# A change to a kernel

A Trainium2 kernel in raw Bass. Each change is traced through the code before it is run; then its result is given, and at the end why.

## The inputs

From the reference program:

~~~python
D_MODEL = 1024
BATCH = 1
SEQ = 512
DEPTH = 2
F32 = jnp.float32
EPS = 1e-6
D_MIX = 2 * D_MODEL
GROUP_WIDTH = D_MIX // 4
CONV_WIDTH = 4
CHUNK = 64
GDN_HEADS = 4
GDN_DK = 128
GDN_DV = GROUP_WIDTH // GDN_HEADS
HGRN_HEADS = 4
HGRN_DK = 128
HGRN_DV = GROUP_WIDTH // HGRN_HEADS
LRU_WIDTH = GROUP_WIDTH
LRU_BLOCKS = 4
LRU_BLOCK_W = LRU_WIDTH // LRU_BLOCKS
LRU_C = 8.0
GLA_HEADS = 4
GLA_DK = 64
GLA_DV = GROUP_WIDTH // GLA_HEADS
GLA_GATE_RANK = 16
GLA_GATE_TAU = 16.0
PEER_HEADS = 8
PEER_NKEYS = 128
PEER_EXPERTS = PEER_NKEYS * PEER_NKEYS
PEER_QDIM = 256
PEER_TOPK = 16
PEER_TOKEN_BLOCK = 128
IN_SIZES = (
    GDN_HEADS * GDN_DK, GDN_HEADS * GDN_DK, GDN_HEADS * GDN_DV, GDN_HEADS * GDN_DV, GDN_HEADS, GDN_HEADS,
    HGRN_HEADS * HGRN_DK, HGRN_HEADS * HGRN_DK, HGRN_HEADS * HGRN_DV, HGRN_HEADS * HGRN_DV,
    LRU_WIDTH, LRU_WIDTH,
    GLA_HEADS * GLA_DK, GLA_HEADS * GLA_DK, GLA_HEADS * GLA_DV, GLA_HEADS * GLA_DV, GLA_GATE_RANK,
)
~~~

The reference program's inputs, by name, type and shape:

~~~text
x: float32 [1, 512, 1024]
norm_mix: float32 [2, 1024]
norm_ffn: float32 [2, 1024]
norm_final: float32 [1024]
w_in: float32 [2, 1024, 6680]
w_out: float32 [2, 2048, 1024]
gdn_conv_w: float32 [2, 4, 1536]
gdn_a_log: float32 [2, 4]
gdn_dt_bias: float32 [2, 4]
gdn_norm: float32 [2, 128]
hgrn_lb_logits: float32 [2, 512]
hgrn_norm: float32 [2, 128]
lru_conv_w: float32 [2, 4, 512]
lru_conv_b: float32 [2, 512]
lru_w_a: float32 [2, 4, 128, 128]
lru_b_a: float32 [2, 512]
lru_w_x: float32 [2, 4, 128, 128]
lru_b_x: float32 [2, 512]
lru_lambda: float32 [2, 512]
gla_w_gate: float32 [2, 16, 256]
gla_b_gate: float32 [2, 256]
gla_norm: float32 [2, 128]
peer_w_q: float32 [2, 1024, 2048]
peer_sub_keys: float32 [2, 8, 2, 128, 128]
peer_u: float32 [2, 16384, 1024]
peer_v: float32 [2, 16384, 1024]
~~~

## The kernel

This version passes the check below. Parts that the changes do not touch are left out, as marked.

~~~python
from contextlib import ExitStack
import numpy as np
# ... lines 3 to 8 stand in the diff
ALU = mybir.AluOpType
ACT = mybir.ActivationFunctionType
AX = mybir.AxisListType
P = 128
T = 512
D = 1024
L = 2
KC = D // P
C = P
NC = T // C
# ... lines 19 to 21 left out
PH, NK, TK = 8, 128, 16
LEVELS = [1 << n for n in range(7)]
BIG = -3.0e38
LN_FLOOR = 2.0 ** -63
XT, HT, RING, YT = 0, 8, 16, 24
NPAGES = 101
RING_SLOTS = 4
C_IN, C_X, C_R, C_I, C_A, SMALL = 89, 67, 71, 75, 79, 83
A_IN, A_Q, A_K, A_V, A_ROWG, A_ROWB, A_EXPG = 40, 53, 57, 61, 65, 66, 67
A_DEC, A_ATT, A_X, A_XT, A_MS, A_R, A_P, A_KD, A_BV, A_S, A_VN = 71, 75, 40, 44, 48, 52, 67, 79, 83, 87, 88
# ... lines 32 to 42 stand in the diff
                  ("conv_c", 16), ("conv_cb", 4), ("b_a", 4), ("b_x", 4), ("lam", 4), ("gla_b", 2), ("lb", 8),
                  ("a_log", 1), ("dt", 1), ("norm_final", 8)):
# ... lines 45 to 47 left out
N_IN = 44 + 8
N_STREAM = N_IN + 16 + 16 + NK
class Tally:
    def __init__(self, eng):
        self.eng, self.put, self.got = eng, {}, {}
    def tell(self, ins, sem):
        ins.then_inc(sem, 1)
        self.put[sem] = self.put.get(sem, 0) + 1
    def done(self, ins, sem):
        self.tell(ins, sem)
        self.eng.wait_ge(sem, self.put[sem])
    def take(self, sem, n=1):
        self.got[sem] = self.got.get(sem, 0) + n
        self.eng.wait_ge(sem, self.got[sem])
def build_program(nc, x, wstream, pcol, small, wgate, skeys, vexp, const_f, const_m, out):
    with ExitStack() as ctx:
        def sb(name, shape, dt=F32):
            return ctx.enter_context(nc.sbuf_tensor(name, shape, dt))
        sems = {}
# ... lines 67 to 73 stand in the diff
        pc = sb("pc", [P, NPC])
# ... lines 75 to 84 stand in the diff
        ident = cf[:, 0:P]
        iota = cf[:, P:2 * P]
# ... lines 87 to 93 left out
        x_loaded, c_loaded, p_loaded, small_loaded, sk_loaded = map(sem, ("x_loaded", "c_loaded", "p_loaded", "small_loaded", "sk_loaded"))
        ring_loaded = [sem(f"ring_loaded{s}") for s in range(RING_SLOTS)]
        v_loaded, out_stored = sem("v_loaded"), sem("out_stored")
        act_step, dve_step, pool_step = sem("act_step"), sem("dve_step"), sem("pool_step")
        x_ready, sq_ready, norm_sum, norm_root, h_ready = map(sem, ("x_ready", "sq_ready", "norm_sum", "norm_root", "h_ready"))
        block_done, evac_done = sem("block_done"), sem("evac_done")
        par_act, par_dve, ones_ready = sem("par_act"), sem("par_dve"), sem("ones_ready")
        tm_done, tm_evac = sem("tm_done"), sem("tm_evac")
        xc_ready, cgate_done, cgate_evac, loga_ready, cexp_ready, cm_ready, csqrt_ready, c_done = map(
            sem, ("xc_ready", "cgate_done", "cgate_evac", "loga_ready", "cexp_ready", "cm_ready", "csqrt_ready", "c_done"))
        aconv_ready, silu_ready, rows_raw, rows_done = map(sem, ("aconv_ready", "silu_ready", "rows_raw", "rows_done"))
        asq_ready, asum_done, aroot_ready, qk_ready = map(sem, ("asq_ready", "asum_done", "aroot_ready", "qk_ready"))
        sp_in, sp_ln = sem("sp_in"), sem("sp_ln")
        bc_done, bc_used, expg_ready, col_done, dec_in, dec_exp, dec_ready = map(
            sem, ("bc_done", "bc_used", "expg_ready", "col_done", "dec_in", "dec_exp", "dec_ready"))
        prod_done, prod_used, tr_done, tr_used = map(sem, ("prod_done", "prod_used", "tr_done", "tr_used"))
        amat_ready, lev_masked, lev_p, lev_pc, lev_d, lev_x = map(sem, ("amat_ready", "lev_masked", "lev_p", "lev_pc", "lev_d", "lev_x"))
        rs_done, r_ready, vn_done, vn_ready, o_done, o_used, s_done, s_ready = map(
            sem, ("rs_done", "r_ready", "vn_done", "vn_ready", "o_done", "o_used", "s_done", "s_ready"))
        osq_ready, osum_done, oroot_ready, y_ready = map(sem, ("osq_ready", "osum_done", "oroot_ready", "y_ready"))
        la_sig, la_lnin, la_ln, la_b, la_diff, la_e, la_q, la_k, la_att, la_used = map(
            sem, ("la_sig", "la_lnin", "la_ln", "la_b", "la_diff", "la_e", "la_q", "la_k", "la_att", "la_used"))
        la_ready, dk_clear, dgate_done = sem("la_ready"), sem("dk_clear"), sem("dgate_done")
# ... lines 117 to 135 stand in the diff
            sp.dma_start(pg(XT, KC), x).then_inc(x_loaded, 16)
            sp.dma_start(cf[:, :], const_f).then_inc(c_loaded, 16)
            sp.dma_start(cm[:, :], const_m).then_inc(c_loaded, 16)
            for l in range(L):
                if l:
                    sp.wait_ge(acc_done, 4 + l * NK // GRP * 8)
                sp.dma_start(pc[:, :], pcol[l]).then_inc(p_loaded, 16)
                sp.dma_start(wg[64:80, :], wgate[l]).then_inc(p_loaded, 16)
                sp.dma_start(pg(SMALL, 4)[:, 0:1792], small[l]).then_inc(small_loaded, 16)
                base = l * N_STREAM
                for n in range(N_IN + 32):
# ... lines 147 to 168 stand in the diff
        JOBS = 45 + 16
        @block.tensor
        def _(pe):
# ... lines 172 to 174 left out
            def norm():
                t.take(sq_ready, 2)
                for k in range(KC):
# ... lines 178 to 185 left out
            def next_slot():
                s = nblk[0] % RING_SLOTS
                pe.wait_ge(ring_loaded[s], 16 * (nblk[0] // RING_SLOTS + 1))
                nblk[0] += 1
                return s
            def project(n):
                for _ in range(n):
                    b, s = bank(), next_slot()
                    for k in range(KC):
                        ins = pe.matmul(ps[:, b, :], slot(s)[:, k, :], hT[:, k, :], start=k == 0, stop=k == KC - 1)
# ... lines 196 to 202 stand in the diff
            def project_tokens():
                for q in range(4):
                    s = next_slot()
                    for k in range(2):
                        for c in range(NC):
                            ins = pe.matmul(ps[:, 2 + c, :], hT[:, 2 * q + k, c * C:(c + 1) * C], slot(s, T)[:, k, :],
                                            start=q == 0 and k == 0, stop=q == 3 and k == 1)
# ... lines 210 to 216 stand in the diff
                        t.take(cgate_evac)
                    pe.matmul(ps[:, 6, :], sw[:, g, :], pg(C_X + g), start=True, stop=True)
                    t.tell(pe.matmul(ps[:, 7, :], sw[:, 4 + g, :], pg(C_X + g), start=True, stop=True), cgate_done)
                t.take(cgate_evac)
            def level_systems(b):
                return [(b, c) for c in range(NC)]
            def transposes(src, use):
                for b in range(NH):
                    for c in range(NC):
# ... lines 226 to 228 left out
            def group_a():
                qT, kT, vT = pg3(A_Q, NH), pg3(A_K, NH), pg3(A_V, NH)
                for m in range(8):
                    t.take(asq_ready)
                    ins = pe.matmul(ps[:, 6 + m % 2, :], ones[:, :], pg(A_X + m), start=True, stop=True)
                    t.tell(ins, asum_done)
                    if m >= 1:
                        t.take(aroot_ready)
# ... lines 237 to 247 stand in the diff
                for rhs in (qT, kT):
                    for h in range(NH):
                        for c in range(NC):
                            ins = pe.matmul(ps[:, 2 + h, c * C:(c + 1) * C], kT[:, h, c * C:(c + 1) * C], rhs[:, h, c * C:(c + 1) * C], start=True, stop=True)
                        t.tell(ins, prod_done)
                    t.take(prod_used, 4)
# ... lines 254 to 260 stand in the diff
                for n in range(7):
                    for b in range(NH):
                        t.take(lev_masked)
                        for c in range(NC):
                            q = slice(c * C, (c + 1) * C)
                            ins = pe.matmul(ps[:, 2 + b, q], MS[:, b, q], X[:, b, q], start=True, stop=True)
                        t.tell(ins, lev_p)
# ... lines 268 to 339 left out
            def out_projection():
                t.take(y_ready, 4)
                for m in range(8):
                    if m >= 2:
                        t.take(op_used)
                    for half in range(2):
# ... lines 346 to 349 left out
                        ins.then_inc(block_done, 1)
                t.take(op_used, 2)
            def router(l):
# ... lines 353 to 356 left out
                for tile in range(NC):
                    if tile:
                        t.take(sc_evac)
                    for hp in range(16):
                        ins = pe.matmul(ps[:, 2 + hp // 4, (hp % 4) * P:(hp % 4 + 1) * P], qT[:, hp, tile * C:(tile + 1) * C], sk[:, hp, :], start=True, stop=True)
                    t.tell(ins, sc_done)
                t.take(sc_evac)
                for tile in range(NC):
                    t.take(sel_ready)
                    if tile:
                        t.take(selt_evac)
                    for k in range(3):
# ... lines 369 to 408 stand in the diff
                project(16)
                pe.wait_ge(small_loaded, 16 * (l + 1))
# ... lines 411 to 422 left out
                head_norm()
                out_projection()
# ... lines 425 to 433 stand in the diff
        def _(act):
            t = Tally(act)
            def f(out_, in_, func, sem_=None, **kw):
                t.done(act.activation(out_, in_, func, **kw), sem_ or act_step)
            def norm(l, first, scale=1.0 / D):
                if first and l == 0:
                    act.wait_ge(x_loaded, 16)
                elif first:
                    act.wait_ge(acc_done, 4 + l * n_grp * 8)
# ... lines 443 to 483 left out
            def linear(f_page, k_page, b_page, n_level_signals):
# ... lines 485 to 490 left out
                for h in range(NH):
                    t.take(tr_done)
                    f(pg(L_KD + h), ps[:, 2 + h, :], ACT.Copy, tr_used)
# ... lines 494 to 501 stand in the diff
                c_in = pg3(C_IN, 4, T + 3)
                evacs(4, lambda m, src: f(c_in[:, m, 3:T + 3], src, ACT.Copy, evac_done))
                evacs(4, lambda m, src: f(pg(YT + 8 + m), src, ACT.Gelu_apprx_tanh, evac_done))
                a_in = pg3(A_IN, 12, T + 3)
                evacs(12, lambda m, src: f(a_in[:, m, 3:T + 3], src, ACT.Copy, evac_done))
                evacs(4, lambda m, src: f(pg(YT + m), src, ACT.Silu, evac_done))
# ... lines 508 to 514 stand in the diff
                for g in range(4):
                    t.take(cgate_done)
# ... lines 517 to 525 left out
                for m in range(12):
# ... lines 527 to 529 left out
                    src = ps[:, jobs[0] % 2, :]
# ... lines 531 to 566 left out
                for m in range(2):
                    t.take(block_done)
                    src = ps[:, jobs[0] % 2, :]
# ... lines 570 to 572 left out
                for m in range(2):
                    t.take(block_done)
                    src = ps[:, jobs[0] % 2, :]
                    jobs[0] += 1
                    f(pg(D_K + 2 * m)[0:64], src[0:64], ACT.Copy)
                    f(pg(D_K + 2 * m + 1)[64:128], src[64:128], ACT.Copy, evac_done)
                evacs(4, lambda m, src: f(pg(YT + 12 + m), src, ACT.Silu, evac_done))
# ... lines 580 to 585 left out
                f(pg(B_F, 4), pg(B_F, 4), ACT.Ln, la_ln)
# ... lines 587 to 592 stand in the diff
                    t.take(sc_done)
                    if tile:
                        t.take(sc_used)
                    f(pg(R_SC, 4), ps[:, 2:6, :], ACT.Copy, sc_evac)
                scores(0)
                for tile in range(NC):
                    if tile + 1 < NC:
                        scores(tile + 1)
                    t.take(best_ready)
                    best = pg(R_SM + 3)[:, 0:P]
                    f(best, best, ACT.Exp, best_exp)
                t.take(sc_used)
# ... lines 605 to 626 stand in the diff
        def _(dve):
            t = Tally(dve)
            mul, add, sub = ALU.mult, ALU.add, ALU.subtract
            def v(ins, sem_=None):
                t.done(ins, sem_ or dve_step)
# ... lines 632 to 642 left out
            def conv(src, w, dst, bias, sem_):
# ... lines 644 to 647 left out
                for k in range(1, 4):
                    stt(dst, src[:, k:k + T], w(k), dst, mul, add, sem_ if k == 3 else None)
# ... lines 650 to 679 left out
            def linear(q, k, v_):
                tt_mask = ident.unsqueeze(1).broadcast_to([P, NC, C])
                v(dve.memset(pg(L_S), 0.0), la_ready)
                for n in range(9):
                    if n:
                        s2 = 2 * LEVELS[min(n, 7) - 1]
                        at = s2 // 2 - 1 if n < 8 else C - 1
# ... lines 687 to 695 left out
                    for h in range(NH):
                        t.take(la_att)
                        dst = pg3(L_ATT, NH)[:, h, :].rearrange("p (c t) -> p c t", t=C)
                        src = ps[:, 2 + h, :].rearrange("p (c t) -> p c t", t=C)
                        if n == 0:
                            tt(dst, src, tt_mask, mul, la_used)
                        else:
                            v(dve.copy_predicated(dst, m_level(n - 1).bitcast(U16).unsqueeze(1).broadcast_to([P, NC, C]), src), la_used)
                t.take(la_k)
                v(dve.memset(pg(L_S), 0.0), s_ready)
                for c in range(NC):
                    state_update(pg3(L_S, NH, C), lambda h, c: pg3(L_B, NH)[:, h, (c + 1) * C - 1:(c + 1) * C], c)
            def scan_chunks(dst, src, data0):
                for c in range(NC):
                    q = slice(c * C, (c + 1) * C)
# ... lines 711 to 717 stand in the diff
                top_f = m1[:, 0:256]
                best_s = m1[:, 256:384].rearrange("p (h k) -> p h k", k=TK)
                best_u = m1[:, 384:512].bitcast(U32)
# ... lines 721 to 737 stand in the diff
                    tt(pg(R_CAND, 4).rearrange("p (h a b) -> p h a b", a=TK, b=TK),
# ... lines 739 to 746 stand in the diff
                    for k in range(2):
# ... lines 748 to 750 left out
                        tt(eq3, iota[:, 0:TK].unsqueeze(1).broadcast_to([P, P, TK]), rank_f[k].unsqueeze(2).broadcast_to([P, P, TK]), ALU.is_equal)
                        tt(eq4, eq4, tf4[:, :, k, :].unsqueeze(2).broadcast_to([P, PH, TK, TK]), mul)
                        v(dve.tensor_reduce(sel[:, k * P:(k + 1) * P], eq3, AX.X, add))
                    t.take(best_exp)
                    e3 = e.rearrange("p (h k) -> p h k", k=TK)
# ... lines 756 to 795 stand in the diff
                a_in, c_in = pg3(A_IN, 12, T + 3), pg3(C_IN, 4, T + 3)
# ... lines 797 to 805 left out
                for m in range(12):
                    if m == 4:
# ... lines 808 to 818 left out
                        tt(pg(YT + 8, 4), pg(YT + 8, 4), pg(C_X, 4), mul, y_ready)
# ... lines 820 to 826 stand in the diff
                for c in range(NC):
                    q = slice(c * C, (c + 1) * C)
                    v(dve.tensor_tensor_scan(row_g[:, q], ones[0:4, :], row_t[:, q], 0.0, mul, add), rows_done if c == NC - 1 else None)
# ... lines 830 to 840 left out
                last = ps[:, 2:6, C - 1:T:C]
# ... lines 842 to 888 left out
                for h in range(NH):
                    scan_chunks(pg(L_B + h), pg(D_F + h // 2), ones[:, :])
                linear(D_Q, D_K, D_V)
                head_norm(L_O, 12, "gla_norm")
                for m in range(8):
                    dve.wait_ge(block_done, l * N_STREAM + N_IN + 2 * m + 2)
                    tt(pg(XT + m), pg(XT + m), ps[:, 6 + m % 2, :], add, op_used)
# ... lines 896 to 903 stand in the diff
            t = Tally(pool)
            pool.wait_ge(c_loaded, 32)
            def linear(k):
                for n in range(1, 9):
                    t.take(la_e)
                    t.take(la_att, NH)
                    t.done(pool.tensor_tensor(pg(L_KS, 4), pg(k, 4), pg(L_E, 4), ALU.mult), la_k)
            for l in range(L):
                t.take(amat_ready)
                for n in range(7):
                    for b in range(NH):
                        if n:
                            t.take(lev_p)
                        t.done(pool.tensor_tensor(pg(A_MS + b).rearrange("p (c t) -> p c t", t=C),
                                                  pg(A_DEC + b).rearrange("p (c t) -> p c t", t=C),
                                                  m_level(n).unsqueeze(1).broadcast_to([P, NC, C]), ALU.mult), lev_masked)
# ... lines 920 to 925 stand in the diff
    masks = [(j // (2 * s) == i // (2 * s)) & (j // s % 2 == 0) & (i // s % 2 == 1) for s in LEVELS] + [i >= j]
    return f, np.concatenate(masks, 1).astype(mybir.dt.np(BF16))
def lay_out(a):
# ... lines 929 to 934 left out
    for l in range(L):
# ... lines 936 to 960 left out
        for k in range(L):
            at = PC["lb"][0] + 4 * k
# ... lines 963 to 984 left out
~~~

## The check

Each version is built for the chip and then run in the instruction-level simulator with its race detector on. The run must end, and the outputs must be finite and agree with the reference within bounds. A version can fail by a data race, a semaphore race, a deadlock, NaN or inf, wrong values, a read of memory that it has not written, or a refusal by the build. The simulator fills memory that was never written with NaN and refuses most reads of bytes that still belong to an earlier tile.

## Change 1, to the kernel above

~~~diff
--- before.py
+++ after.py
@@ -3,6 +3,7 @@
 import concourse.bass as bass
 from concourse import mybir
 F32 = mybir.dt.float32
+F32R = mybir.dt.float32r
 BF16 = mybir.dt.bfloat16
 U16 = mybir.dt.uint16
 U32 = mybir.dt.uint32
@@ -32,11 +33,14 @@
 LB_K, L_B, L_E, L_QS, L_KS, L_ATT, L_KD, L_O, L_S = 40, 44, 48, 53, 57, 61, 67, 71, 66
 B_Q, B_F, B_V = 89, 93, 97
 D_Q, D_K, D_F, D_V = 75, 79, 83, 85
-R_Q, R_SK, R_SC, R_TMP, R_CAND, R_EQ, R_SM, R_SEL = 24, 40, 44, 48, 49, 53, 57, 61
-V_BUF, GELU, IJW, G_BUF = 24, 32, 34, 37
-OH_B, OH_A = 24, 28
-CHUNK_I = 64
+R_Q, R_SK, R_SC, R_CAND, R_EQ, R_SM, R_SEL, R_TMP = 24, 40, 44, 48, 52, 56, 60, 64
+G_RING, V_RAW, GELU, IJW = 8, 24, 32, 34
+OH_B, OH_A, STAGE = 40, 44, 48
+SPLIT = 40
+S_UHI, S_ULO, S_VHI, S_VLO, S_CHI, S_CLO, S_HHI, S_HLO = 0, 8, 16, 24, 32, 36, 43, 51
+UNIT = 4
 GRP = 4
+NG = 64
 PC = {}
 _at = 0
 for _name, _n in (("norm_mix", 8), ("norm_ffn", 8), ("conv_a", 48), ("gdn_norm", 1), ("hgrn_norm", 1), ("gla_norm", 1),
@@ -67,7 +71,10 @@
         def sem(name):
             sems[name] = ctx.enter_context(nc.semaphore(name))
             return sems[name]
-        arena = sb("arena", [P, NPAGES * T])
+        front = sb("front", [P, SPLIT * T])
+        with nc.sbuf_tensor("back", [P, (NPAGES - SPLIT) * T], F32) as back:
+            pass
+        halves = sb("halves", [P, (NPAGES - SPLIT) * T], F32R)
         cf = sb("cf", [P, 2 * P])
         cm = sb("cm", [P, 8 * P], BF16)
         ones = sb("ones", [P, P])
@@ -75,10 +82,16 @@
         wg = sb("wg", [80, 2 * P])
         cols = sb("cols", [P, 96])
         ps = ctx.enter_context(nc.psum_tensor("ps", [P, 8, T], F32))
+        def mem(lo, hi, parts=slice(0, P)):
+            at = SPLIT * T
+            assert hi <= at or lo >= at
+            return front[parts, lo:hi] if hi <= at else back[parts, lo - at:hi - at]
         def pg(a, n=1):
-            return arena[:, a * T:(a + n) * T]
+            return mem(a * T, (a + n) * T)
         def pg3(a, n, w=T):
-            return arena[:, a * T:a * T + n * w].rearrange("p (n t) -> p n t", t=w)
+            return mem(a * T, a * T + n * w).rearrange("p (n t) -> p n t", t=w)
+        def hf(a, n=1):
+            return halves[:, a * T:(a + n) * T]
         def par(name, k=0, n=1):
             o = PC[name][0] + k
             return pc[:, o:o + n]
@@ -117,19 +130,24 @@
         op_done, op_used = sem("op_done"), sem("op_used")
         wq_evac, sc_done, sc_evac, sc_used, best_ready, best_exp, sel_ready, selt_done, selt_evac = map(
             sem, ("wq_evac", "sc_done", "sc_evac", "sc_used", "best_ready", "best_exp", "sel_ready", "selt_done", "selt_evac"))
-        hot_ready, outer_done, gate_stored = sem("hot_ready"), sem("outer_done"), sem("gate_stored")
-        act_done, gelu_ready, coef_ready, mix_done, acc_done = map(sem, ("act_done", "gelu_ready", "coef_ready", "mix_done", "acc_done"))
-        lowrank = arena[64:80, A_ROWG * T:(A_ROWG + 1) * T]
+        hot_ready, outer_done, gate_staged = sem("hot_ready"), sem("outer_done"), sem("gate_staged")
+        gate_stored = [sem(f"gate_stored{k}") for k in range(2)]
+        gate_loaded, h_hi, h_split = sem("gate_loaded"), sem("h_hi"), sem("h_split")
+        u_hi, u_split, v_hi, v_split, c_ready, c_hi = map(sem, ("u_hi", "u_split", "v_hi", "v_split", "c_ready", "c_hi"))
+        gelu_ready, coef_ready, mix_done, acc_done = map(sem, ("gelu_ready", "coef_ready", "mix_done", "acc_done"))
+        gates_dram = nc.dram_tensor("gates_dram", (L, T // NG, P, NK * NG), F32, kind="Internal").ap()
+        lowrank = mem(A_ROWG * T, (A_ROWG + 1) * T, slice(64, 80))
         block = ctx.enter_context(nc.Block())
         yT = pg3(YT, NM)
         hT = pg3(HT, KC)
         xT = pg3(XT, KC)
         n_grp = NK // GRP
-        g_chunk = CHUNK_I // GRP
+        n_gran = T // NG
+        n_unit = T // UNIT
         def slot(s, w=P):
-            return arena[:, (RING + 2 * s) * T:(RING + 2 * s + 2) * T].rearrange("p (k m) -> p k m", m=w)
-        gates = pg3(G_BUF, CHUNK_I)
-        v_buf = arena[:, V_BUF * T:(V_BUF + 2 * GRP) * T].rearrange("p (b d) -> p b d", b=GRP)
+            return mem((RING + 2 * s) * T, (RING + 2 * s + 2) * T).rearrange("p (k m) -> p k m", m=w)
+        def stage(k):
+            return pg(STAGE + 16 * k, 16).rearrange("p (i n) -> p i n", n=NG)
         @block.sync
         def _(sp):
             t = Tally(sp)
@@ -147,22 +165,39 @@
                     k = base + n
                     if k >= RING_SLOTS:
                         sp.wait_ge(block_done, k - RING_SLOTS + 1)
-                    sp.dma_start(arena[:, (RING + 2 * (n % 4)) * T:(RING + 2 * (n % 4) + 2) * T], wstream[k]).then_inc(ring_loaded[n % 4], 16)
+                    sp.dma_start(mem((RING + 2 * (n % 4)) * T, (RING + 2 * (n % 4) + 2) * T), wstream[k]).then_inc(ring_loaded[n % 4], 16)
                     if n == N_IN + 16:
                         t.take(y_ready, 4)
                         sp.dma_start(pg(R_SK, 4), skeys[l]).then_inc(sk_loaded, 16)
-                k0 = base + N_IN + 32
-                for ch in range(NK // CHUNK_I):
-                    with sp.Fori(0, g_chunk) as g:
-                        for s in range(GRP):
-                            sp.wait_ge(block_done, g * GRP + (k0 + ch * CHUNK_I + s - RING_SLOTS + 1))
-                            sp.dma_start(arena[:, (RING + 2 * s) * T:(RING + 2 * s + 2) * T],
-                                         wstream[bass.ds(g * GRP + (k0 + ch * CHUNK_I + s), 1)].rearrange("a p n -> p (a n)")
-                                         ).then_inc(ring_loaded[s], 16)
-                        sp.wait_ge(mix_done, g * 8 + ((l * n_grp + ch * g_chunk) * 8 + 1))
-                        sp.wait_ge(gate_stored, (l * 2 + ch + 1) * (T // 8) + 2)
-                        sp.dma_start(v_buf, vexp[bass.ds(g + (l * n_grp + ch * g_chunk), 1)].rearrange("a b p d -> p (a b) d")
-                                     ).then_inc(v_loaded, 16)
+                for q in range(n_gran):
+                    sp.wait_ge(gate_staged, UNIT + l * n_unit + (q + 1) * NG // UNIT)
+                    sp.dma_start(gates_dram[l, q], pg(STAGE + 16 * (q % 2), 16)).then_inc(gate_stored[q % 2], 16)
+                def load_keys(g, waits):
+                    for s in range(GRP):
+                        waits(s)
+                        sp.dma_start(mem((RING + 2 * s) * T, (RING + 2 * s + 2) * T),
+                                     wstream[bass.ds(g * GRP + (base + N_IN + 32 + s), 1)].rearrange("a p n -> p (a n)")
+                                     ).then_inc(ring_loaded[s], 16)
+                def load_values(g):
+                    sp.dma_start(pg(V_RAW, 2 * GRP).rearrange("p (b d) -> p b d", b=GRP),
+                                 vexp[bass.ds(g + l * n_grp, 1)].rearrange("a b p d -> p (a b) d")).then_inc(v_loaded, 16)
+                def load_gates(g):
+                    src = gates_dram[l].rearrange("q j (i n) -> j i q n", n=NG)
+                    for b in range(GRP):
+                        sp.dma_start(pg(G_RING + b).rearrange("p (q n) -> p q n", n=NG),
+                                     src[:, bass.ds(g * GRP + b, 1)].rearrange("j a q n -> j (a q) n")).then_inc(gate_loaded, 16)
+                load_keys(0, lambda s: sp.wait_ge(block_done, base + N_IN + 32 + s - RING_SLOTS + 1))
+                load_values(0)
+                for k in range(2):
+                    sp.wait_ge(gate_stored[k], 16 * (n_gran // 2) * (l + 1))
+                sp.wait_ge(h_split, l + 1)
+                load_gates(0)
+                with sp.Fori(0, n_grp - 1) as g:
+                    load_keys(g + 1, lambda s: sp.wait_ge(u_split, g * GRP + (l * NK + s + 1)))
+                    sp.wait_ge(v_split, g * GRP + (l * NK + GRP))
+                    load_values(g + 1)
+                    sp.wait_ge(coef_ready, g * GRP + (l * NK + GRP))
+                    load_gates(g + 1)
             sp.wait_ge(h_ready, 2 * L + 1)
             sp.dma_start(out, pg(HT, KC)).then_inc(out_stored, 16)
             sp.wait_ge(out_stored, 16)
@@ -196,7 +231,7 @@
                     ins.then_inc(block_done, 1)
             def project_small():
                 b = bank()
-                sw = arena[:, SMALL * T:SMALL * T + 768].rearrange("p (k m) -> p k m", m=96)
+                sw = mem(SMALL * T, SMALL * T + 768).rearrange("p (k m) -> p k m", m=96)
                 for k in range(KC):
                     ins = pe.matmul(ps[0:96, b, :], sw[:, k, :], hT[:, k, :], start=k == 0, stop=k == KC - 1)
                 t.tell(ins, rows_raw)
@@ -210,7 +245,7 @@
                     ins.then_inc(block_done, 1)
                 t.take(tm_evac)
             def group_c():
-                sw = arena[:, SMALL * T + 768:SMALL * T + 1792].rearrange("p (g m) -> p g m", m=P)
+                sw = mem(SMALL * T + 768, SMALL * T + 1792).rearrange("p (g m) -> p g m", m=P)
                 for g in range(4):
                     t.take(xc_ready)
                     if g:
@@ -237,11 +272,11 @@
                 t.take(aroot_ready)
                 t.take(rows_done)
                 for c in range(NC):
-                    pe.transpose(ps[:, 6, c * 4:c * 4 + 4], arena[0:4, A_ROWG * T + c * C:A_ROWG * T + (c + 1) * C], ident[0:4, 0:4])
-                    ins = pe.transpose(ps[:, 6, 16 + c * 4:20 + c * 4], arena[0:4, A_ROWB * T + c * C:A_ROWB * T + (c + 1) * C], ident[0:4, 0:4])
+                    pe.transpose(ps[:, 6, c * 4:c * 4 + 4], mem(A_ROWG * T + c * C, A_ROWG * T + (c + 1) * C, slice(0, 4)), ident[0:4, 0:4])
+                    ins = pe.transpose(ps[:, 6, 16 + c * 4:20 + c * 4], mem(A_ROWB * T + c * C, A_ROWB * T + (c + 1) * C, slice(0, 4)), ident[0:4, 0:4])
                 t.tell(ins, col_done)
                 for h in range(NH):
-                    ins = pe.matmul(ps[:, 2 + h, :], ident[0:4, h:h + 1].broadcast_to([4, P]), arena[0:4, A_ROWG * T:(A_ROWG + 1) * T], start=True, stop=True)
+                    ins = pe.matmul(ps[:, 2 + h, :], ident[0:4, h:h + 1].broadcast_to([4, P]), mem(A_ROWG * T, (A_ROWG + 1) * T, slice(0, 4)), start=True, stop=True)
                 t.tell(ins, bc_done)
                 t.take(bc_used)
                 t.take(qk_ready, 2)
@@ -254,7 +289,7 @@
                 transposes(kT, None)
                 transposes(vT, None)
                 for h in range(NH):
-                    ins = pe.matmul(ps[:, 2 + h, :], ident[0:4, h:h + 1].broadcast_to([4, P]), arena[0:4, A_ROWB * T:(A_ROWB + 1) * T], start=True, stop=True)
+                    ins = pe.matmul(ps[:, 2 + h, :], ident[0:4, h:h + 1].broadcast_to([4, P]), mem(A_ROWB * T, (A_ROWB + 1) * T, slice(0, 4)), start=True, stop=True)
                 t.tell(ins, bc_done)
                 X, XTr, MS, PP = pg3(A_X, NH), pg3(A_XT, NH), pg3(A_MS, NH), pg3(A_P, NH)
                 t.take(amat_ready)
@@ -369,40 +404,46 @@
                         ins = pe.transpose(ps[:, 6, k * P:(k + 1) * P], pg(R_SEL + tile)[:, k * P:(k + 1) * P], ident)
                     t.tell(ins, selt_done)
                 t.take(selt_evac)
-            def build_gates(l, ch):
-                base = (l * 2 + ch) * (T // 8)
-                hb, ha = pg3(OH_B, 16, P), pg3(OH_A, 16, CHUNK_I)
+            def build_gates(l):
+                hb, ha = pg3(OH_B, 16, P), pg3(OH_A, 16, P)
                 with pe.Fori(0, T // 16) as i:
-                    for half in range(2):
-                        pe.wait_ge(hot_ready, i * 2 + (base + half + 1))
-                        pe.wait_ge(gate_stored, i * 2 + (base + half + 1))
-                        for k in range(8):
-                            ins = pe.matmul(ps[:, half, k * CHUNK_I:(k + 1) * CHUNK_I], hb[:, 8 * half + k, :], ha[:, 8 * half + k, :], start=True, stop=True)
+                    for u in range(4):
+                        pe.wait_ge(hot_ready, i * 4 + (l * n_unit + u + 1))
+                        pe.wait_ge(gate_staged, i * 4 + (l * n_unit + u + 1))
+                        for k in range(UNIT):
+                            ins = pe.matmul(ps[:, u, k * P:(k + 1) * P], hb[:, UNIT * u + k, :], ha[:, UNIT * u + k, :], start=True, stop=True)
                         ins.then_inc(outer_done, 1)
-            def experts(l, ch):
-                g0 = l * n_grp + ch * g_chunk
-                pe.wait_ge(gate_stored, (l * 2 + ch + 1) * (T // 8) + 2)
-                with pe.Fori(0, g_chunk) as g:
+            def halves3(w_hi, w_lo, m_hi, m_lo):
+                return (w_hi, m_hi), (w_hi, m_lo), (w_lo, m_hi)
+            def experts(l):
+                n0, g0 = l * NK, l * n_grp
+                pe.wait_ge(gate_staged, UNIT + (l + 1) * n_unit)
+                pe.wait_ge(h_split, l + 1)
+                with pe.Fori(0, n_grp) as g:
                     for b in range(GRP):
-                        pe.wait_ge(ring_loaded[b], g * 16 + 16 * ((N_STREAM * l + N_IN + 32) // 4 + ch * g_chunk + 1))
-                        pe.wait_ge(gelu_ready, g * GRP + (g0 * GRP + b + 1))
+                        pe.wait_ge(u_split, g * GRP + (n0 + b + 1))
+                        pe.wait_ge(gelu_ready, g * GRP + (n0 + b + 1))
                         for k in range(KC):
-                            ins = pe.matmul(ps[:, b % 2, :], slot(b)[:, k, :], hT[:, k, :], start=k == 0, stop=k == KC - 1)
+                            q = slice(k * P, (k + 1) * P)
+                            terms = halves3(hf(S_UHI + 2 * b, 2)[:, q], hf(S_ULO + 2 * b, 2)[:, q], hf(S_HHI + k), hf(S_HLO + k))
+                            for n, (w, m) in enumerate(terms):
+                                ins = pe.matmul(ps[:, b % 2, :], w, m, start=k == 0 and n == 0, stop=k == KC - 1 and n == 2)
                         ins.then_inc(block_done, 1)
-                    pe.wait_ge(v_loaded, g * 16 + 16 * (g0 + 1))
-                    for m in range(8):
-                        if m == 0:
-                            pe.wait_ge(coef_ready, g * GRP + (g0 * GRP + GRP + 2))
-                        pe.wait_ge(acc_done, g * 8 + (g0 * 8 + m + 1))
+                    pe.wait_ge(v_split, g * GRP + (n0 + GRP))
+                    pe.wait_ge(coef_ready, g * GRP + (n0 + GRP))
+                    for m_ in range(8):
+                        pe.wait_ge(acc_done, g * 8 + (g0 * 8 + m_ + 1))
+                        q = slice(m_ * P, (m_ + 1) * P)
                         for b in range(GRP):
-                            ins = pe.matmul(ps[:, 2 + m % 4, :], v_buf[:, b, m * P:(m + 1) * P],
-                                            gates[:, bass.ds(g * GRP + b, 1), :].rearrange("p a t -> p (a t)"), start=b == 0, stop=b == GRP - 1)
+                            terms = halves3(hf(S_VHI + 2 * b, 2)[:, q], hf(S_VLO + 2 * b, 2)[:, q], hf(S_CHI + b), hf(S_CLO + b))
+                            for n, (w, m) in enumerate(terms):
+                                ins = pe.matmul(ps[:, 2 + m_ % 4, :], w, m, start=b == 0 and n == 0, stop=b == GRP - 1 and n == 2)
                         ins.then_inc(mix_done, 1)
-                pe.wait_ge(acc_done, (g0 + g_chunk) * 8 + 4)
+                pe.wait_ge(acc_done, (g0 + n_grp) * 8 + 4)
             pe.wait_ge(c_loaded, 32)
             t.take(ones_ready)
-            for k in range(3):
-                pe.matmul(ps[:, 6, 0:P], ones[:, :], ones[:, :], start=True, stop=True).then_inc(mix_done if k == 2 else outer_done, 1)
+            for k in range(5):
+                pe.matmul(ps[:, 6, 0:P], ones[:, :], ones[:, :], start=True, stop=True).then_inc(mix_done if k == 4 else outer_done, 1)
             for l in range(L):
                 norm()
                 project(8)
@@ -425,9 +466,8 @@
                 norm()
                 project(16)
                 router(l)
-                for ch in range(NK // CHUNK_I):
-                    build_gates(l, ch)
-                    experts(l, ch)
+                build_gates(l)
+                experts(l)
                 nblk[0] += NK
             norm()
         @block.scalar
@@ -494,8 +534,8 @@
                 recurrence(L_O, False)
                 head_norm(L_O)
             t.take(ones_ready)
-            for k in range(4):
-                f(ps[:, k % 2, k:k + 1], ones[:, 0:1], ACT.Copy, gate_stored if k < 2 else gelu_ready)
+            for k in range(6):
+                f(ps[:, k % 2, k:k + 1], ones[:, 0:1], ACT.Copy, gate_staged if k < 4 else gelu_ready)
             for l in range(L):
                 norm(l, True)
                 params(l)
@@ -508,7 +548,7 @@
                 t.take(rows_raw)
                 src = ps[:, jobs[0] % 2, :]
                 jobs[0] += 1
-                row_g, row_b, row_t = (arena[0:4, a * T:(a + 1) * T] for a in (A_ROWG, A_ROWB, A_S))
+                row_g, row_b, row_t = (mem(a * T, (a + 1) * T, slice(0, 4)) for a in (A_ROWG, A_ROWB, A_S))
                 f(row_g, src[0:4], ACT.Identity, bias=par("dt")[0:4])
                 f(lowrank, src[64:80], ACT.Copy)
                 f(row_b, src[32:36], ACT.Sigmoid, evac_done)
@@ -587,6 +627,8 @@
                 linear(B_F, LB_K, L_B, 9)
                 linear(D_F, D_K, L_B, 9)
                 norm(l, False)
+                act.wait_ge(h_ready, 2 * l + 2)
+                f(hf(S_HHI, KC), pg(HT, KC), ACT.Copy, h_hi)
                 t.got[block_done] += 16
                 evacs(16, store(R_Q))
                 def scores(tile):
@@ -605,22 +647,38 @@
                 for tile in range(NC):
                     t.take(selt_done)
                     f(pg3(IJW, 3)[:, :, tile * C:(tile + 1) * C], ps[:, 6, 0:3 * P].rearrange("p (k t) -> p k t", k=3), ACT.Copy, selt_evac)
-                for ch in range(NK // CHUNK_I):
-                    base = (l * 2 + ch) * (T // 8)
-                    if ch:
-                        act.wait_ge(mix_done, (l * n_grp + ch * g_chunk) * 8 + 1)
-                    with act.Fori(0, T // 16) as i:
-                        for half in range(2):
-                            act.wait_ge(outer_done, i * 2 + (base + half + 3))
-                            act.activation(gates[:, :, bass.ds(i * 16 + 8 * half, 8)],
-                                           ps[:, half, :].rearrange("p (n i) -> p i n", n=8), ACT.Copy).then_inc(gate_stored, 1)
-                    g0 = l * n_grp + ch * g_chunk
-                    k0 = l * N_STREAM + N_IN + 32 + ch * CHUNK_I
-                    with act.Fori(0, g_chunk) as g:
-                        for b in range(GRP):
-                            act.wait_ge(block_done, g * GRP + (k0 + b + 1))
-                            act.wait_ge(coef_ready, g * GRP + (g0 * GRP + b + 1))
-                            act.activation(pg(GELU + b % 2), ps[:, b % 2, :], ACT.Gelu_apprx_tanh).then_inc(gelu_ready, 1)
+                for q in range(n_gran):
+                    if q >= 2 or l:
+                        act.wait_ge(gate_stored[q % 2], 16 * (l * n_gran // 2 + q // 2))
+                    with act.Fori(0, NG // 16) as i:
+                        for u in range(4):
+                            act.wait_ge(outer_done, i * 4 + (UNIT + l * n_unit + q * NG // UNIT + u + 1))
+                            act.activation(stage(q % 2)[:, :, bass.ds(i * 16 + UNIT * u, UNIT)],
+                                           ps[:, u, :].rearrange("p (n i) -> p i n", n=UNIT), ACT.Copy).then_inc(gate_staged, 1)
+                n0, g0, k0 = l * NK, l * n_grp, l * N_STREAM + N_IN + 32
+                def split_keys(g, free):
+                    for s in range(GRP):
+                        act.wait_ge(ring_loaded[s], g * 16 + 16 * (k0 // 4 + 1))
+                        free(s)
+                        act.activation(hf(S_UHI + 2 * s, 2), pg(RING + 2 * s, 2), ACT.Copy).then_inc(u_hi, 1)
+                def group(g, last):
+                    act.wait_ge(v_loaded, g * 16 + 16 * (g0 + 1))
+                    act.wait_ge(mix_done, g * 8 + (g0 * 8 + 1))
+                    for b in range(GRP):
+                        act.activation(hf(S_VHI + 2 * b, 2), pg(V_RAW + 2 * b, 2), ACT.Copy).then_inc(v_hi, 1)
+                        act.wait_ge(block_done, g * GRP + (k0 + b + 1))
+                        act.wait_ge(c_ready, g * GRP + (n0 + b + 1))
+                        act.activation(pg(GELU + b % 2), ps[:, b % 2, :], ACT.Gelu_apprx_tanh).then_inc(gelu_ready, 1)
+                        act.wait_ge(c_ready, g * GRP + (n0 + b + 3))
+                        act.activation(hf(S_CHI + b), pg(G_RING + b), ACT.Copy).then_inc(c_hi, 1)
+                    if not last:
+                        split_keys(g + 1, lambda s: act.wait_ge(block_done, g * GRP + (k0 + s + 1)))
+                for k in range(2):
+                    act.wait_ge(gate_stored[k], 16 * (n_gran // 2) * (l + 1))
+                split_keys(0, lambda s: None)
+                with act.Fori(0, n_grp - 1) as g:
+                    group(g, False)
+                group(n_grp - 1, True)
                 t.got[block_done] = (l + 1) * N_STREAM
             norm(L, True)
         @block.vector
@@ -711,7 +769,7 @@
                     v(dve.tensor_tensor_scan(dst[:, q], data0, src[:, q], 0.0, mul, add))
             def router(l):
                 sc, cand, eq = pg3(R_SC, 16, P), pg3(R_CAND, 8, 256), pg(R_EQ, 4)
-                tmp, tmp2 = pg(R_TMP)[:, 0:P], pg(R_TMP)[:, P:P + 256]
+                tmp, tmp2 = pg3(R_TMP, 4, P), pg3(R_TMP + 1, 4, 256)
                 m0, m1, m2, m3 = (pg(R_SM + k) for k in range(4))
                 top_s = m0[:, 0:256].rearrange("p (h k) -> p h k", k=TK)
                 top_i = m0[:, 256:512].bitcast(U32).rearrange("p (h k) -> p h k", k=TK)
@@ -721,17 +779,27 @@
                 rank_f = [m2[:, 0:P], m2[:, P:2 * P]]
                 rank_u = [m2[:, 2 * P:3 * P].bitcast(U32), m2[:, 3 * P:4 * P].bitcast(U32)]
                 e, total = m3[:, 0:P], m3[:, P:P + 8]
-                def top16(scores, work, s, i):
-                    v(dve.max(s[:, 0:8], scores))
-                    v(dve.max_index(i[:, 0:8], s[:, 0:8], scores))
-                    v(dve.match_replace(work, s[:, 0:8], scores, BIG))
-                    v(dve.max(s[:, 8:16], work))
-                    v(dve.max_index(i[:, 8:16], s[:, 8:16], work))
+                def top16(lots):
+                    at = [0] * len(lots)
+                    steps = (lambda x, w, s, i: dve.max(s[:, 0:8], x),
+                             lambda x, w, s, i: dve.max_index(i[:, 0:8], s[:, 0:8], x),
+                             lambda x, w, s, i: dve.match_replace(w, s[:, 0:8], x, BIG),
+                             lambda x, w, s, i: dve.max(s[:, 8:16], w),
+                             lambda x, w, s, i: dve.max_index(i[:, 8:16], s[:, 8:16], w))
+                    for n, step in enumerate(steps):
+                        for k, lot in enumerate(lots):
+                            if n:
+                                dve.wait_ge(dve_step, at[k])
+                            t.tell(step(*lot), dve_step)
+                            at[k] = t.put[dve_step]
+                def settle():
+                    dve.wait_ge(dve_step, t.put[dve_step])
                 for tile in range(NC):
                     t.take(sc_evac)
                     sel = pg(R_SEL + tile)
-                    for hp in range(16):
-                        top16(sc[:, hp, :], tmp, top_s[:, hp, :], top_i[:, hp, :])
+                    for q in range(0, 16, 4):
+                        top16([(sc[:, q + k, :], tmp[:, k, :], top_s[:, q + k, :], top_i[:, q + k, :]) for k in range(4)])
+                        settle()
                     v(dve.tensor_copy(top_f, m0[:, 256:512].bitcast(U32)), sc_used)
                     ts4 = m0[:, 0:256].rearrange("p (h s k) -> p h s k", s=2, k=TK)
                     tf4 = top_f.rearrange("p (h s k) -> p h s k", s=2, k=TK)
@@ -739,8 +807,9 @@
                        ts4[:, :, 0, :].unsqueeze(3).broadcast_to([P, PH, TK, TK]),
                        ts4[:, :, 1, :].unsqueeze(2).broadcast_to([P, PH, TK, TK]), add)
                     bu = best_u.rearrange("p (h k) -> p h k", k=TK)
-                    for h in range(PH):
-                        top16(cand[:, h, :], tmp2, best_s[:, h, :], bu[:, h, :])
+                    for q in range(0, PH, 4):
+                        top16([(cand[:, q + k, :], tmp2[:, k, :], best_s[:, q + k, :], bu[:, q + k, :]) for k in range(4)])
+                        settle()
                     tt(e.rearrange("p (h k) -> p h k", k=TK), best_s, best_s[:, :, 0:1].broadcast_to([P, PH, TK]), sub, best_ready)
                     v(dve.tensor_scalar(rank_u[0], best_u, 4, None, ALU.logical_shift_right))
                     v(dve.tensor_scalar(rank_u[1], best_u, 15, None, ALU.bitwise_and))
@@ -756,40 +825,53 @@
                     v(dve.tensor_reduce(total, e3, AX.X, add))
                     v(dve.reciprocal(total, total))
                     tt(sel[:, 2 * P:3 * P].rearrange("p (h k) -> p h k", k=TK), e3, total.unsqueeze(2).broadcast_to([P, PH, TK]), mul, sel_ready)
-            def experts(l, ch):
-                base = (l * 2 + ch) * (T // 8)
-                hb, ha = pg3(OH_B, 16, P), pg3(OH_A, 16, CHUNK_I)
+            def experts(l):
+                hb, ha = pg3(OH_B, 16, P), pg3(OH_A, 16, P)
                 it, jt, wt = (pg(IJW + k) for k in range(3))
-                if ch == 0:
-                    dve.wait_ge(selt_evac, NC * (l + 1))
+                dve.wait_ge(selt_evac, NC * (l + 1))
                 with dve.Fori(0, T // 16) as i:
-                    for half in range(2):
-                        dve.wait_ge(outer_done, i * 2 + (base + half + 1))
-                        for k in range(8):
-                            n = i * 16 + (8 * half + k)
-                            s = 8 * half + k
+                    for u in range(4):
+                        dve.wait_ge(outer_done, i * 4 + (l * n_unit + u + 1))
+                        for k in range(UNIT):
+                            s = UNIT * u + k
+                            n = i * 16 + s
                             dve.tensor_scalar(hb[:, s, :], iota, jt[:, bass.ds(n, 1)], wt[:, bass.ds(n, 1)], ALU.is_equal, mul)
-                            ins = dve.tensor_scalar(ha[:, s, :], iota[:, ch * CHUNK_I:(ch + 1) * CHUNK_I], it[:, bass.ds(n, 1)], None, ALU.is_equal)
+                            ins = dve.tensor_scalar(ha[:, s, :], iota, it[:, bass.ds(n, 1)], None, ALU.is_equal)
                         ins.then_inc(hot_ready, 1)
-                g0 = l * n_grp + ch * g_chunk
-                with dve.Fori(0, g_chunk) as g:
+                n0, g0 = l * NK, l * n_grp
+                def split_keys(g):
+                    for s in range(GRP):
+                        dve.wait_ge(u_hi, g * GRP + (n0 + s + 1))
+                        dve.tensor_tensor(hf(S_ULO + 2 * s, 2), pg(RING + 2 * s, 2), hf(S_UHI + 2 * s, 2).bitcast(F32), sub).then_inc(u_split, 1)
+                def group(g, last):
                     for b in range(GRP):
-                        dve.wait_ge(gelu_ready, g * GRP + (g0 * GRP + b + 3))
-                        gb = gates[:, bass.ds(g * GRP + b, 1), :].rearrange("p a t -> p (a t)")
-                        dve.tensor_tensor(gb, gb, pg(GELU + b % 2), mul).then_inc(coef_ready, 1)
+                        dve.wait_ge(v_hi, g * GRP + (n0 + b + 1))
+                        dve.tensor_tensor(hf(S_VLO + 2 * b, 2), pg(V_RAW + 2 * b, 2), hf(S_VHI + 2 * b, 2).bitcast(F32), sub).then_inc(v_split, 1)
+                        if b == 0:
+                            dve.wait_ge(gate_loaded, g * 64 + 64 * (g0 + 1))
+                        dve.wait_ge(gelu_ready, g * GRP + (n0 + b + 3))
+                        dve.tensor_tensor(pg(G_RING + b), pg(G_RING + b), pg(GELU + b % 2), mul).then_inc(c_ready, 1)
+                        dve.wait_ge(c_hi, g * GRP + (n0 + b + 1))
+                        dve.tensor_tensor(hf(S_CLO + b), pg(G_RING + b), hf(S_CHI + b).bitcast(F32), sub).then_inc(coef_ready, 1)
+                    if not last:
+                        split_keys(g + 1)
                     for m in range(8):
                         dve.wait_ge(mix_done, g * 8 + (g0 * 8 + m + 2))
                         if m == 0:
                             dve.wait_ge(acc_done, g * 8 + (g0 * 8 + 4))
                         dve.tensor_tensor(pg(XT + m), pg(XT + m), ps[:, 2 + m % 4, :], add).then_inc(acc_done, 1)
-                dve.wait_ge(acc_done, (g0 + g_chunk) * 8 + 4)
+                split_keys(0)
+                with dve.Fori(0, n_grp - 1) as g:
+                    group(g, False)
+                group(n_grp - 1, True)
+                dve.wait_ge(acc_done, (g0 + n_grp) * 8 + 4)
             v(dve.memset(cols[:, :], 0.0))
             v(dve.memset(eps_c, EPS))
             v(dve.memset(ones[:, :], 1.0), ones_ready)
             for k in range(4):
                 v(dve.memset(ps[:, 2 + k, 0:1], 0.0), acc_done)
             for k in range(2):
-                v(dve.memset(ps[:, 2, 0:1], 0.0), coef_ready)
+                v(dve.memset(ps[:, 2, 0:1], 0.0), c_ready)
             dve.wait_ge(c_loaded, 32)
             for l in range(L):
                 j0 = l * JOBS
@@ -820,7 +902,7 @@
                         v(dve.memset(pg(D_K, 4), 0.0), c_done)
                     dve.wait_ge(evac_done, j0 + 8 + m + 1)
                     conv(a_in[:, m, :], lambda k: par("conv_a", 4 * m + k), pg(A_Q + m), None, aconv_ready)
-                row_g, row_t = (arena[0:4, a * T:(a + 1) * T] for a in (A_ROWG, A_S))
+                row_g, row_t = (mem(a * T, (a + 1) * T, slice(0, 4)) for a in (A_ROWG, A_S))
                 t.take(sp_ln)
                 stt(row_g, row_g, 0.0, row_t, ALU.max, add)
                 ts(row_t, row_g, alog_e[0:4], -1.0, mul, mul)
@@ -896,8 +978,7 @@
                 v(dve.memset(tmpc, 0.0), x_ready)
                 norm("norm_ffn")
                 router(l)
-                for ch in range(NK // CHUNK_I):
-                    experts(l, ch)
+                experts(l)
             norm("norm_final")
         @block.gpsimd
         def _(pool):
@@ -920,6 +1001,8 @@
                 t.take(lev_p, NH)
                 linear(LB_K)
                 linear(D_K)
+                t.take(h_hi)
+                t.done(pool.tensor_tensor(hf(S_HLO, KC), pg(HT, KC), hf(S_HHI, KC).bitcast(F32), ALU.subtract), h_split)
 def constants():
     j, i = np.arange(P)[:, None], np.arange(P)[None, :]
     f = np.concatenate([np.eye(P), np.broadcast_to(i, (P, P))], 1).astype(np.float32)
~~~

### Trace

1. Hunks in order.
- `F32R` is added. New pages: R_CAND 48, R_EQ 52, R_SM 56, R_SEL 60, R_TMP 64, G_RING 8, V_RAW 24, OH_B 40, OH_A 44, STAGE 48, SPLIT 40, and the S_* offsets.
- `arena` becomes `front` (40 pages), `back` (61 pages, its `with` closed at once) and `halves` (F32R, same size), reached through `mem` and `hf`.
- New semaphores and `gates_dram`.
- SP: 8 granule stores per layer, then key, value and gate loads per group.
- PE: `arena` becomes `mem`; `build_gates` uses banks 0-3; `experts` uses three F32R terms; primers become outer_done 4, mix_done 1.
- ACT: primers gate_staged 4, gelu_ready 2; `hf(S_HHI)` copy after `norm(l, False)`; staging; `split_keys`; `group`.
- DVE: `top16` takes four lots; one-hot builds; low halves; two primers move from coef_ready to c_ready.
- Pool: `hf(S_HLO)` subtract.

2. Aliasing. The size of `halves` equals that of the released `back`. Separate placement would need (40+61+61) × 2 KiB = 324 KiB, above the 224 KiB partition, so the layout is read as an overlay: `hf(a)` is page 40+a. UHI 40-47, ULO 48-55, VHI 56-63, VLO 64-71, CHI 72-75, CLO 76-79, HHI 83-90, HLO 91-98. Every `hf` region is read only under the name `halves`, after a write under that name. The next layer writes `back` again before its shown reads (`small` into pages 83-86, evacuations into 89+, 40+).

3. `mem` assert: A_IN needs 12 × 515 words from page 40; yT is pages 24-39; stage(1) is 64-79; `tmp2` is 65-66. No shown range crosses page 40.

4. HHI/HLO write. Pages 83-98 held D_F, D_V, B_Q, B_F, B_V. ACT waits `h_ready` ≥ 2l+2, which DVE raises in `norm("norm_ffn")`, after the `op_used` adds and so after all mixers. Pool waits `h_hi`, and its earlier work ends in `done`. The router pages (24-66) and stages (48-79) stop short of 83. No overlap results. For layer 1, `small[l]` into page 83 waits `acc_done` ≥ 260, which follows the last `mix_done` of PE, the last reader of HHI.

5. G_RING (8-11) overwrites hT. Is every hT reader finished? `load_gates(0)` follows `h_split` ≥ l+1 (Pool after ACT) and `gate_stored`, which descends from PE's `build_gates`, behind `project(16)` in matmul order. Readers are covered.

6. Gate building, l=0, unit n=4i+u. PE waits `hot_ready` ≥ n+1 and `gate_staged` ≥ n+1; four primers mean unit n-4, same bank, has been staged. ACT waits `outer_done` ≥ 4+16q+4i+u+1, which is unit n done. DVE waits `outer_done` ≥ n+1, so slot u is free. Last unit 127: values 128, 132, 128. Layer 1 adds 128 everywhere. Primer totals match: five matmuls give 4+1, six copies give 4+2.

7. Staging. SP waits `gate_staged` ≥ 4+16(q+1): 20 for q=0, 132 for q=7. ACT at q=2 waits `gate_stored[0]` ≥ 16, at q=7 `gate_stored[1]` ≥ 48 (stores 1, 3, 5). At l=1, q=0 it needs 64. A second store on one semaphore is issued only after ACT restaged, which waited on the first, so counts are unambiguous. Stage 0 (48-63) covers R_SEL 60-63; ACT took `selt_done` four times before, which descends from DVE's last `sel_ready`.

8. First splits. UHI overlays OH_B and OH_A (40-47); ULO, VHI, VLO, CHI, CLO overlay the stages. ACT waits both `gate_stored` ≥ 64(l+1) before `split_keys(0)`, so all stores, stagings and PE reads of `hb`, `ha` are over. DVE's ULO write waits `u_hi`, VLO waits `v_hi`, CLO waits `c_hi`, all raised after those waits.

9. Ring counts. k0 = 84, 84//4 = 21 loads per slot, so ACT waits 16 × 22 = 352 at g=0. N_STREAM = 212 gives 53 per slot; layer 1 has k0 = 296, 74 loads. `load_keys(0)` waits `block_done` 81..84. `load_keys(g+1)` waits `u_split` ≥ 4g+s+1, after ACT and DVE both read the slot.

10. `load_values(0)` has no wait of its own and writes pages 24-31, which are R_Q, written by `evacs(16, store(R_Q))` and read by the router matmuls. Is it ordered? SP has already waited `gate_staged` ≥ 132, which follows the router and every evacuation. That wait closes it.

11. Group loop, g=0, n0=0. ACT b=0: VHI (v_loaded 16, mix_done 1), `block_done` 85, `c_ready` 1 (primer), gelu raises `gelu_ready` to 3. DVE waits 3, multiplies, `c_ready` becomes 3; ACT waits n0+b+3 = 3, copies CHI, DVE writes CLO. PE b=2 waits `gelu_ready` 3, so bank 0 was read. GELU page b%2 reuse waits `c_ready` ≥ e+1, expert e-2 done. PE mix waits `v_split` 4 and `coef_ready` 4; the latter now has no primer, and all its waits (PE, SP) use n0+4g+4. No cycle appears.

12. Rewrites in later groups. VHI and CHI at g wait `mix_done` ≥ 8g+1, all of group g-1 mixed; VLO and CLO follow through `v_hi`, `c_hi`. UHI slot s waits `block_done` k0+4g+s+1; ULO follows `u_hi`. DVE's read of UHI at g precedes `u_split`, then `block_done`, then ACT's rewrite. DVE's read of CHI(b) precedes `coef_ready`, then `mix_done`. G_RING reload waits `coef_ready` 4g+4, V_RAW reload `v_split` 4g+4. `gate_loaded` is shared by four DMAs, waited at the full 64(g+1), with the next four gated behind it. Last group g=31: `acc_done` ends at 4+256 = 260, matching SP's constant.

13. Layer seam. SP's next `base` loads wait `block_done` ≥ k-3 = 209..212 for k=212..215; those blocks follow `u_split` of group 31, so ring readers are done.

14. `top16`. Step n of lot k waits the `dve_step` value of step n-1 of the same lot; lots use separate `tmp[:, k]` and outputs; `settle()` precedes each reuse and the `top_f` copy. R_CAND 48-51 and R_SC 44-47 stay disjoint.

15. Indices and values. PSUM holds [j, (token, i)], viewed "p i n" into stage [j, i, n]; the load picks i = 4g+b as [j, q, n], token 64q+n. Each load has 256-byte runs, 1024 descriptors. No DMA touches F32R, so no cast is needed. Hi plus lo with three terms drops only lo × lo. The Trainium skill does not say what ScalarE, VectorE or GpSimd do when writing float32r, nor that it is refused; all F32R matmul operands come from engine writes with that dtype, and both operands share it.

16. Weighing. No traced access lacks an ordering wait, counts agree across both layers, and no value fault was found. Remaining exposure: the builder's handling of the overlay and of F32R outputs, and the omitted lines. The riskiest new accesses are the first writes through `hf` over the one-hot and stage pages, closed by `act.wait_ge(gate_stored[k], 16 * (n_gran // 2) * (l + 1))`. The version is expected to pass.

Verdict before the run: it passes the check (chance of passing: 64 in 100).

### Result

The version passed the check.

## Why change 1 passed

A near version read memory that it had not written, or went out of bounds:

~~~text
RuntimeError: Attempt to read data for sbuf tensor front (id: 7) accessed memory that's potentially conflicting with
  - arena (line 74, 
~~~

From that version to this one (the hunks that bear on the fault; 13 others are left out):

~~~diff
--- before.py
+++ after.py
@@ -37,5 +37,5 @@
 G_RING, V_RAW, GELU, IJW = 8, 24, 32, 34
 OH_B, OH_A, STAGE = 40, 44, 48
-SPLIT = 37
+SPLIT = 40
 S_UHI, S_ULO, S_VHI, S_VLO, S_CHI, S_CLO, S_HHI, S_HLO = 0, 8, 16, 24, 32, 36, 43, 51
 UNIT = 4
@@ -72,7 +72,7 @@
             sems[name] = ctx.enter_context(nc.semaphore(name))
             return sems[name]
-        with nc.sbuf_tensor("arena", [P, NPAGES * T], F32) as arena:
+        front = sb("front", [P, SPLIT * T])
+        with nc.sbuf_tensor("back", [P, (NPAGES - SPLIT) * T], F32) as back:
             pass
-        front = sb("front", [P, SPLIT * T])
         halves = sb("halves", [P, (NPAGES - SPLIT) * T], F32R)
         cf = sb("cf", [P, 2 * P])
@@ -83,10 +83,12 @@
         cols = sb("cols", [P, 96])
         ps = ctx.enter_context(nc.psum_tensor("ps", [P, 8, T], F32))
+        def mem(lo, hi, parts=slice(0, P)):
+            at = SPLIT * T
+            assert hi <= at or lo >= at
+            return front[parts, lo:hi] if hi <= at else back[parts, lo - at:hi - at]
         def pg(a, n=1):
-            return arena[:, a * T:(a + n) * T]
+            return mem(a * T, (a + n) * T)
         def pg3(a, n, w=T):
-            return arena[:, a * T:a * T + n * w].rearrange("p (n t) -> p n t", t=w)
-        def fr(a, n=1):
-            return front[:, a * T:(a + n) * T]
+            return mem(a * T, a * T + n * w).rearrange("p (n t) -> p n t", t=w)
         def hf(a, n=1):
             return halves[:, a * T:(a + n) * T]
@@ -627,5 +629,5 @@
                 norm(l, False)
                 act.wait_ge(h_ready, 2 * l + 2)
-                f(hf(S_HHI, KC), fr(HT, KC), ACT.Copy, h_hi)
+                f(hf(S_HHI, KC), pg(HT, KC), ACT.Copy, h_hi)
                 t.got[block_done] += 16
                 evacs(16, store(R_Q))
@@ -659,15 +661,15 @@
                         act.wait_ge(ring_loaded[s], g * 16 + 16 * (k0 // 4 + 1))
                         free(s)
-                        act.activation(hf(S_UHI + 2 * s, 2), fr(RING + 2 * s, 2), ACT.Copy).then_inc(u_hi, 1)
+                        act.activation(hf(S_UHI + 2 * s, 2), pg(RING + 2 * s, 2), ACT.Copy).then_inc(u_hi, 1)
                 def group(g, last):
                     act.wait_ge(v_loaded, g * 16 + 16 * (g0 + 1))
                     act.wait_ge(mix_done, g * 8 + (g0 * 8 + 1))
                     for b in range(GRP):
-                        act.activation(hf(S_VHI + 2 * b, 2), fr(V_RAW + 2 * b, 2), ACT.Copy).then_inc(v_hi, 1)
+                        act.activation(hf(S_VHI + 2 * b, 2), pg(V_RAW + 2 * b, 2), ACT.Copy).then_inc(v_hi, 1)
                         act.wait_ge(block_done, g * GRP + (k0 + b + 1))
                         act.wait_ge(c_ready, g * GRP + (n0 + b + 1))
                         act.activation(pg(GELU + b % 2), ps[:, b % 2, :], ACT.Gelu_apprx_tanh).then_inc(gelu_ready, 1)
                         act.wait_ge(c_ready, g * GRP + (n0 + b + 3))
-                        act.activation(hf(S_CHI + b), fr(G_RING + b), ACT.Copy).then_inc(c_hi, 1)
+                        act.activation(hf(S_CHI + b), pg(G_RING + b), ACT.Copy).then_inc(c_hi, 1)
                     if not last:
                         split_keys(g + 1, lambda s: act.wait_ge(block_done, g * GRP + (k0 + s + 1)))
~~~

The weakest place is the naming of overlaid SBUF. The rule comes from the check and the message, not from a skill page: most reads are refused while the bytes still belong to another tensor.

The near version released `arena` at once and allocated `front` and `halves` after it. `pg` still wrote through `arena`, while `fr` read through `front`, and `fr` stands only as an input in these lines. The message names that pair: a read of `front` conflicting with `arena`. It does not name the instruction; likely it is `f(hf(S_HHI, KC), fr(HT, KC), ACT.Copy, h_hi)`, the first printed `fr` read on ACT. The wait `act.wait_ge(h_ready, 2 * l + 2)` stands there too, so if it is that read, order was not the fault.

Here `return front[parts, lo:hi] if hi <= at else back[parts, lo - at:hi - at]` gives pages 0 to 39 one name for writes and reads. `SPLIT = 40` keeps `yT`, pages 24 to 39, on one side for the `assert`. The original kernel was protected by its single name, `arena`.

The remaining overlay is `halves` on `back`; 324 KiB apart would exceed a 224 KiB partition. Each `hf` range is written under `halves` before it is read: `hf(S_UHI + 2 * s, 2)` before `u_hi`. Float32r writes on the chip: not run.

The trace in hindsight. The forecast was right. Step 2 decided it by testing each `hf` read against a write under the same name, with step 3 on the `mem` assert.

Step 2 inferred the overlay from sizes, and its claim that `back` is rewritten before reads covers printed lines only. Step 4 rested on the left-out DVE `norm` for where `h_ready` rises. Step 16 listed the builder's handling of the overlay as exposure but named an ordering risk as the riskiest access, while the near version broke on the name under which `front` was read, a check the trace left implicit in `mem`.

The pass settles that the build accepts the allocation and the F32R outputs, and that three terms meet the bounds in the simulator. It settles nothing about the chip.

To carry over. When a change lays a second SBUF tensor over released space to give the bytes another name or dtype, check for each read that the last write of those bytes used the same tensor name; a semaphore wait does not satisfy the simulator on this point.
